# A change to a kernel

A Trainium2 kernel in Tile. Each change is traced through the code before it is run; then its result is given, and at the end why.

## The inputs

From the reference program:

~~~python
D_MODEL = 1024
BATCH = 1
SEQ = 1024
DEPTH = 1
DA_HEADS = 8
DA_HEAD_DIM = 64
DA_V_DIM = 2 * DA_HEAD_DIM
DA_QK_WIDTH = DA_HEADS * 2 * DA_HEAD_DIM
DA_V_WIDTH = DA_HEADS * DA_V_DIM
DA_Q_BLOCK = 128
SSD_D_INNER = 2 * D_MODEL
SSD_HEAD_DIM = 64
SSD_HEADS = SSD_D_INNER // SSD_HEAD_DIM
SSD_GROUPS = 4
SSD_HEADS_PER_GROUP = SSD_HEADS // SSD_GROUPS
SSD_D_STATE = 128
SSD_BC_WIDTH = SSD_GROUPS * SSD_D_STATE
SSD_XBC_WIDTH = SSD_D_INNER + 2 * SSD_BC_WIDTH
SSD_CONV = 4
SSD_CHUNK = 256
DT_MIN = 0.001
DT_MAX = 0.1
N_BRANCHES = 2
IN_SPLITS = (DA_QK_WIDTH, DA_QK_WIDTH, DA_V_WIDTH, SSD_D_INNER, SSD_XBC_WIDTH, SSD_HEADS, N_BRANCHES * D_MODEL)
IN_WIDTH = sum(IN_SPLITS)
PEER_N_KEYS = 128
PEER_N_EXPERTS = PEER_N_KEYS * PEER_N_KEYS
PEER_HEADS = 8
PEER_TOPK = 16
PEER_QUERY_DIM = 256
PEER_HALF_DIM = PEER_QUERY_DIM // 2
PEER_TOKEN_BLOCK = 512
ALPHA = (2 * DEPTH) ** 0.25
BETA = (8 * DEPTH) ** -0.25
EPS = 1e-5
~~~

The reference program's inputs, by name, type and shape:

~~~text
x: float32 [1, 1024, 1024]
c: float32 [1, 1024]
w_ada: float32 [1, 1024, 6144]
b_ada: float32 [1, 6144]
w_in: float32 [1, 1024, 10272]
conv_w: float32 [1, 4, 3072]
conv_b: float32 [1, 3072]
dt_bias: float32 [1, 32]
a_log: float32 [1, 32]
d_skip: float32 [1, 32]
ssd_norm_w: float32 [1, 2048]
lambda_q1: float32 [1, 64]
lambda_k1: float32 [1, 64]
lambda_q2: float32 [1, 64]
lambda_k2: float32 [1, 64]
da_subln_w: float32 [1, 128]
w_attn_branch: float32 [1, 1024, 1024]
w_ssd_branch: float32 [1, 2048, 1024]
w_out: float32 [1, 1024, 1024]
ln1_g: float32 [1, 1024]
ln1_b: float32 [1, 1024]
peer_w_query: float32 [1, 1024, 2048]
peer_sub_keys: float32 [1, 2, 128, 128]
peer_u: float32 [1, 16384, 1024]
peer_v: float32 [1, 16384, 1024]
ln2_g: float32 [1, 1024]
ln2_b: float32 [1, 1024]
~~~

## The kernel

This version passes the check below. Parts that the changes do not touch are left out, as marked.

~~~python
import math
from collections import deque
from contextlib import ExitStack
from itertools import chain, islice
from types import SimpleNamespace
import concourse.bass as bass
import concourse.tile as tile
from concourse import mybir
from concourse.masks import make_identity
F32 = mybir.dt.float32
F32R = mybir.dt.float32r
I32 = mybir.dt.int32
BF16 = mybir.dt.bfloat16
U32 = mybir.dt.uint32
AF = mybir.ActivationFunctionType
ALU = mybir.AluOpType
AX = mybir.AxisListType
P = 128
D = 1024
T = 1024
TH = 512
KD = 8
HEADS = 8
GROUPS = 4
NSEL = 128
NCAND = 50
ALPHA = 2.0 ** 0.25
EPS = 1e-5
LAMBDA_INIT = 0.8 - 0.6 * math.exp(0.0)
BIG = 1.0e30
ROW_LEN = [16 // (i + 1) for i in range(8)]
ROW_OFF = [sum(ROW_LEN[:i]) for i in range(8)]
def bcast_rows(ap, offset, n, parts=P):
    return bass.AP(tensor=ap.tensor, offset=ap.offset + offset, ap=[[0, parts], [1, n]])
PACED = mybir.EngineType.DVE, mybir.EngineType.SP
class Block:
    n_two = 15
    n_four = 5
    n_row = 7
    n_row2 = 6
    ahead = 1000000
    ratio = 0.55
    ratio1 = 0.5
    ratio2 = 0.35
    lag = 6, 2
    few = 1, 1
    banks = {"pj0": 1, "pj1": 1, "ms": 3, "S": 3}
    def __init__(self, ctx, tc, a, out):
        self.tc, self.nc, self.a, self.out = tc, tc.nc, a, out
        self.ctx = ctx
    def setup(self):
        nc, tc, a, ctx = self.nc, self.tc, self.a, self.ctx
        self.dr = ctx.enter_context(tc.tile_pool(name="dr", bufs=1, space=bass.MemoryType.DRAM))
        self.ps = ctx.enter_context(tc.tile_pool(name="ps", bufs=2, space=bass.MemoryType.PSUM))
        cp, dr = self.cp, self.dr
        self.silu_c()
        self.ident = cp.tile([P, P], F32, name="ident")
        make_identity(nc, self.ident)
        self.ones = cp.tile([P, 1], F32, name="ones")
        nc.vector.memset(self.ones, 1.0)
        self.sel_last = cp.tile([P, P], F32, name="sel_last")
        nc.vector.memset(self.sel_last, 1.0)
        nc.gpsimd.affine_select(
            self.sel_last, self.sel_last, pattern=[[0, P]], compare_op=ALU.is_ge, fill=0.0,
            base=-(P - 1), channel_multiplier=1,
        )
        self.dist = cp.tile([P, T], F32, name="dist")
        nc.gpsimd.iota(
            self.dist, pattern=[[-1, T]], base=896, channel_multiplier=1,
            allow_small_or_imprecise_dtypes=True,
        )
        nc.gpsimd.affine_select(
            self.dist, self.dist, pattern=[[-1, T]], compare_op=ALU.is_ge, fill=BIG,
            base=896, channel_multiplier=1,
        )
        self.tri = cp.tile([P, 384], F32, name="tri")
        nc.vector.memset(self.tri, 1.0)
        for lo in (0, 256):
            nc.gpsimd.affine_select(
                self.tri[:, lo : lo + P], self.tri[:, lo : lo + P], pattern=[[1, P]],
                compare_op=ALU.is_ge, fill=0.0, base=0, channel_multiplier=-1,
            )
        self.iota_c = cp.tile([P, NCAND], F32, name="iota_c")
        nc.gpsimd.iota(
            self.iota_c, pattern=[[1, NCAND]], base=0, channel_multiplier=0,
            allow_small_or_imprecise_dtypes=True,
        )
        self.mod_d = dr.tile([24, P], F32, name="mod_d")
        self.cum_d = dr.tile([2, 32, TH], F32, name="cum_d")
        self.kT_d = dr.tile([HEADS, P, TH], F32, name="kT_d")
        self.v_d = dr.tile([HEADS, P, 4, P], F32, name="v_d")
        self.state_d = dr.tile([GROUPS, P, 512], F32, name="state_d")
        self.m_d = dr.tile([2, P, KD, TH], F32, name="m_d")
        self.b_d = dr.tile([2, P, KD, TH], F32, name="b_d")
        self.x1_d = dr.tile([T, D], F32, name="x1_d")
        self.h2_d = dr.tile([T, D], F32, name="h2_d")
        self.sc_d = dr.tile([8, P, 16, P], F32, name="sc_d")
        self.h2s_d = [dr.tile([P, KD, TH - P * self.few[0]], F32R, name=f"h2s_d{i}") for i in range(2)]
        self.g_d = {
            hb * 4 + t: dr.tile([P * P * P, 1], F32, name=f"g_d{hb * 4 + t}")
            for hb in range(2) for t in range(self.few[hb], 4)
        }
    def parameters(self):
        nc, a, cp = self.nc, self.a, self.cp
        def put(dst, src):
            i = nc.sync.dma_start(dst, src)
            self.behind(i.ins, self.after[i.ins.engine])
        def load(name, shape, src):
            t = cp.tile(shape, F32, name=name)
            put(t, src)
            return t
        conv_w = load("conv_w", [P, 24, 4], a["conv_w"])
        conv_b = load("conv_b", [P, 24], a["conv_b"])
        self.ln1 = load("ln1", [P, 2, KD], a["ln1"])
        self.norm_w = load("norm_w", [P, 16], a["norm_w"])
        subln = load("subln", [P, 1], a["subln"])
        dt_bias = load("dt_bias", [32, 1], a["dt_bias"])
        a_log = load("a_log", [32, 1], a["a_log"])
        self.dt_bias = dt_bias
        self.keysT = load("keysT", [P, 2, P], a["keysT"])
        self.conv_w, self.conv_b = conv_w, conv_b
        nc.vector.tensor_scalar_mul(conv_w, conv_w, 0.5)
        nc.vector.tensor_scalar_mul(conv_b, conv_b, 0.5)
        self.subln = cp.tile([P, 1], F32, name="sublns")
        nc.vector.tensor_scalar_mul(self.subln, subln, 1.0 - LAMBDA_INIT)
        self.dskip = cp.tile([P, 16], F32, name="dskip")
        ds = a["d_skip"]
        for hf in range(2):
            put(
                self.dskip[hf * 64 : hf * 64 + 64, :],
                bass.AP(tensor=ds.tensor, offset=ds.offset + hf, ap=[[0, 64], [2, 16]]),
            )
        self.neg_a = cp.tile([32, 1], F32, name="neg_a")
        nc.scalar.activation(self.neg_a, a_log, AF.Exp)
        nc.vector.tensor_scalar_mul(self.neg_a, self.neg_a, -1.0)
        lq = self.gp.tile([P, 4, 64], F32, name="lq", tag="val")
        for i in range(4):
            put(lq[:, i, :], bcast_rows(a["lambdas"], i * 64, 64))
        lp = self.gp.tile([P, 2, 64], F32, name="lp", tag="top")
        nc.vector.tensor_tensor(lp, lq[:, 0:2, :], lq[:, 2:4, :], op=ALU.mult)
        ls = cp.tile([P, 2], F32, name="ls")
        nc.vector.tensor_reduce(ls, lp, axis=AX.X, op=ALU.add)
        nc.scalar.activation(ls, ls, AF.Exp)
        self.neg_lam = cp.tile([P, 1], F32, name="neg_lam")
        nc.vector.scalar_tensor_tensor(
            self.neg_lam, ls[:, 1:2], -LAMBDA_INIT, ls[:, 0:1], op0=ALU.add, op1=ALU.subtract
        )
        self.halo = cp.tile([P, 24, 3], F32, name="halo")
        nc.vector.memset(self.halo, 0.0)
        self.iota_p = cp.tile([P, 1], F32, name="iota_p")
        nc.gpsimd.iota(
            self.iota_p, pattern=[[0, 1]], base=0, channel_multiplier=1,
            allow_small_or_imprecise_dtypes=True,
        )
    def psum(self, name, tag=None):
        if tag is None:
            self.turn ^= 1
            tag = f"pj{self.turn}"
        return self.ps.tile([P, 512], F32, name=name, tag=tag, bufs=self.banks[tag])
    def two(self, name, shape=(P, 512), dtype=F32):
        return self.mp.tile(list(shape), dtype, name=name, tag="two", bufs=self.n_two)
    def four(self, name, shape=(P, 1024), dtype=F32):
        return self.mp.tile(list(shape), dtype, name=name, tag="four", bufs=self.n_four)
    def wsplit(self, src, kk=KD, scale=None, cols=P, after=None):
        nc, wp = self.nc, self.wp
        raw = wp.tile([P, kk, P], F32, name="wraw", tag="wraw", bufs=3)
        hi = wp.tile([P, kk, P], F32R, name="whi", tag="whi", bufs=2)
        lo = wp.tile([P, kk, P], F32R, name="wlo", tag="wlo", bufs=2)
        if cols < P:
            nc.vector.memset(raw, 0.0)
        nc.sync.dma_start(raw[:, :, :cols], src)
        if scale is None:
            nc.scalar.copy(hi, raw)
            i = nc.vector.tensor_tensor(lo, raw, hi.bitcast(F32), op=ALU.subtract)
        else:
            nc.scalar.activation(hi, raw, AF.Copy, scale=scale)
            i = nc.vector.scalar_tensor_tensor(
                lo, raw, scale, hi.bitcast(F32), op0=ALU.mult, op1=ALU.subtract
            )
        if after:
            self.behind(i.ins, after)
        return hi, lo
    def rsqrt(self, x, pool, name):
        nc = self.nc
        y, t = [pool.tile(list(x.shape), F32, name=name + c, tag=name + c, bufs=2) for c in "yt"]
        nc.vector.tensor_scalar(
            y.bitcast(I32), x.bitcast(I32), -0.5, 1597463007.0, op0=ALU.mult, op1=ALU.add
        )
        for _ in range(3):
            nc.vector.tensor_tensor(t, y, y, op=ALU.mult)
            nc.vector.scalar_tensor_tensor(t, t, -0.5, x, op0=ALU.mult, op1=ALU.mult)
            nc.vector.scalar_tensor_tensor(y, t, 1.5, y, op0=ALU.add, op1=ALU.mult)
        return y
    def split(self, hi, lo, src):
        nc = self.nc
        nc.scalar.copy(hi, src)
        nc.vector.tensor_tensor(lo, src, hi.bitcast(F32), op=ALU.subtract)
    def proj(self, w, r, name, kk=KD, ps=None):
        ps = self.psum(name) if ps is None else ps
        self.projs([w], r, [ps], kk)
        return ps
    def parts(self, w, r, name):
        ps = self.psum(name)
        for k in (0, 3, 6):
            self.projs([w], r, [ps], ks=range(k, min(k + 3, KD)))
            if k < 6:
                yield 1.9
        return ps
    def projs(self, ws, r, pss, kk=KD, ks=None):
        first = True
        for k in ks or range(kk):
            for w, ps in zip(ws, pss):
                for n, (x, y) in enumerate(((0, 0), (0, 1), (1, 0))):
                    i = self.nc.tensor.matmul(
                        ps, w[x][:, k, :], r[y][:, k, :], start=k + n == 0, stop=k == kk - 1 and n == 2
# ... lines 216 to 221 left out
    def behind(self, ins, name):
        self.tc.add_manual_dep(
            ins, name,
            mybir.DependencyInfo(mybir.DependencyClass.NoSync, mybir.DependencyReason.DATA),
            reason="order",
        )
    def turned(self, ps, src, inline=False):
        for tt in range(4):
            sl = slice(tt * P, tt * P + P)
            i = self.nc.tensor.transpose(ps[:, sl], src[:, sl], self.ident)
            if inline:
                self.behind(i.ins, self.last)
                self.last = i.ins.name
        return ps
    def silu_c(self):
        nc = self.nc
        self.b_col = self.cp.tile([P, 48], F32, name="b_col")
        self.acc = self.cp.tile([P, 48, 2], F32, name="mod_acc")
        self.mod = self.cp.tile([P, 48], F32, name="mod")
        c, th = self.row("c_row"), self.row("c_th")
        nc.scalar.dma_start(c, bcast_rows(self.a["c"], 0, D))
        nc.scalar.dma_start(self.b_col, self.a["b_col"])
# ... lines 244 to 247 left out
        for i, tag in enumerate(("cand", "ci")):
            self.cs.append(self.gp.tile([P, 512], F32, name="cs", tag=tag, bufs=1))
            sl = slice(i * 512, i * 512 + 512)
            nc.vector.scalar_tensor_tensor(self.cs[i], th[:, sl], 1.0, c[:, sl], op0=ALU.add, op1=ALU.mult)
    def modulation(self, b):
        nc = self.nc
        w = self.row("wada")
        load = nc.sync.dma_start(w, self.a["w_adaT"][b])
        for i, cs in enumerate(self.cs):
            wi = w[:, i * 512 : i * 512 + 512]
            nc.vector.scalar_tensor_tensor(
# ... lines 259 to 265 left out
    def modulation_rest(self):
        for b in range(16, 48):
            self.modulation(b)
            yield 3
        nc = self.nc
        ps = self.psum("ps_mod2", tag="ms")
        nc.tensor.transpose(ps[:24, :P], self.mod[:, 24:48], self.ident)
        t = self.row("modl")[:24, :P]
        nc.vector.tensor_copy(t, ps[:24, :P])
        nc.sync.dma_start(self.mod_d, t)
        m = self.cp.tile([P, 24], F32, name="mod2")
        nc.vector.tensor_copy(m[:, 0:8], self.mod[:, 16:24])
        nc.vector.tensor_tensor(m[:, 16:24], self.ln1[:, 0, :], self.mod[:, 32:40], op=ALU.mult)
        nc.vector.tensor_tensor(m[:, 8:16], self.ln1[:, 1, :], self.mod[:, 32:40], op=ALU.mult)
        nc.vector.tensor_tensor(m[:, 8:16], m[:, 8:16], self.mod[:, 24:32], op=ALU.add)
        self.mod2 = m
    def clear(self):
        z = self.row("zero")
        self.nc.vector.memset(z, 0.0)
        for g in self.g_d.values():
            v = g.rearrange("(c p a b) o -> c p a (b o)", c=8, p=P, b=D)
            for c in range(8):
                self.nc.sync.dma_start(v[c], z.unsqueeze(1).to_broadcast([P, 2, D]))
                yield 6.0
        self.cleared = True
    def row(self, name):
        if self.dp and name == "grow":
            return self.dp.tile([P, D], F32, name=name, tag="row2", bufs=self.n_row2)
        return self.gp.tile([P, D], F32, name=name, tag="row", bufs=self.n_row)
    def hidden(self, hb):
        nc, a = self.nc, self.a
        hi = self.bp.tile([P, KD, TH], F32R, name="hhi", tag="hhi")
        lo = self.bp.tile([P, KD, TH], F32R, name="hlo", tag="hlo")
        for k in range(KD):
            x, h = self.two("xT"), self.two("hT")
            loads = [nc.sync.dma_start(x, a["xT"][k * P : k * P + P, hb * TH : hb * TH + TH])]
            if not hb:
                loads += [self.modulation(k), self.modulation(8 + k)]
                for i in loads:
                    if self.after:
                        self.behind(i.ins, self.after[i.ins.engine])
                    self.after = {i.ins.engine: i.ins.name}
            nc.scalar.activation(
                h, x, AF.Identity, scale=self.mod[:, 8 + k : 9 + k], bias=self.mod[:, k : k + 1]
            )
            if hb:
                nc.vector.tensor_copy(hi[:, k, :], h)
            else:
                nc.scalar.copy(hi[:, k, :], h)
            eng = nc.vector if hb else nc.gpsimd
            eng.tensor_tensor(lo[:, k, :], h, hi[:, k, :].bitcast(F32), op=ALU.subtract)
        return hi, lo
    def qkv(self, hb, h, hT, out):
        nc, a = self.nc, self.a
        q, k, v = self.two("q"), self.two("k"), self.two("v", (P, 4, P))
        if hb + h:
            nc.scalar.copy(q, (yield from self.parts(self.wsplit(a["w_in"][h]), hT, "ps_q")))
            yield 1.4
            nc.scalar.copy(k, (yield from self.parts(self.wsplit(a["w_in"][8 + h]), hT, "ps_k")))
        else:
            pss = [self.psum("ps_q"), self.psum("ps_k")]
            self.projs([self.wsplit(a["w_in"][0]), self.wsplit(a["w_in"][8])], hT, pss)
            nc.scalar.copy(q, pss[0])
            nc.scalar.copy(k, pss[1])
        ks, vs = [k], [v]
        if hb:
            k0, v0 = self.two("k0"), self.two("v0", (P, 4, P))
            nc.sync.dma_start(k0, self.kT_d[h])
            nc.sync.dma_start(v0, self.v_d[h])
            ks, vs = [k0, k], [v0, v]
        out.append((q, ks, vs))
        yield 1.4 if hb + h else 10.4
        vT = self.two("vT")
        nc.scalar.copy(vT, (yield from self.parts(self.wsplit(a["w_in"][16 + h]), hT, "ps_vT")))
        yield 1.4
        nc.scalar.copy(v.rearrange("p a b -> p (a b)"), self.turned(self.psum("ps_v", tag="ms"), vT))
        if hb == 0:
            nc.scalar.dma_start(self.kT_d[h], k)
            nc.scalar.dma_start(self.v_d[h], v)
        yield 0.5
    def head(self, hb, h, big, qkv):
        hd = SimpleNamespace(hb=hb, big=big)
        hd.q, hd.ks, hd.vs = qkv
        hd.bias = self.four("bias")
        c_lo = 896 - (hb * 512 + 384)
        self.nc.scalar.mul(hd.bias[:, c_lo:], self.dist[:, c_lo:], -8.0 * 2.0 ** (-(h + 1)))
        hd.on = self.two("on", (P, 4, P))
        hd.ms = self.mp.tile([P, 4], F32, name="att_m", tag="att_m", bufs=2)
        return hd
    def att_scores(self, u, j):
# ... lines 356 to 358 left out
        if j == 0:
            u.e, u.st = [], self.mp.tile([P, 10], F32, name="att_s", tag="att_s", bufs=6)
# ... lines 361 to 388 left out
    def att_turn(self, u):
        nc = self.nc
        u.aT = self.four("aT", (P, 8, P))
        for k0 in range(0, u.nk, 4):
            kn = min(4, u.nk - k0)
            ps = self.psum("ps_aT", tag="ms")
            for kt in range(kn):
                nc.tensor.transpose(
                    ps[:, kt * P : kt * P + P], u.e[0][:, (k0 + kt) * P : (k0 + kt + 1) * P], self.ident
                )
            nc.scalar.copy(u.aT[:, k0 : k0 + kn, :].rearrange("p a b -> p (a b)"), ps[:, : kn * P])
    def att_values(self, u):
        nc, hd = self.nc, u.hd
        av = self.psum("ps_av", tag="ms")
        for kt in range(u.nk):
            nc.tensor.matmul(
                av[:, :P], u.aT[:, kt, :], hd.vs[kt // 4][:, kt % 4, :], start=kt == 0, stop=kt == u.nk - 1
            )
        sq = self.mp.tile([P, P], F32, name="att_q", tag="att_q", bufs=2)
        nc.scalar.activation(
            sq, av[:, :P], AF.Square, scale=u.st[:, 4:5], accum_out=hd.ms[:, u.qt : u.qt + 1]
        )
        nc.scalar.mul(hd.on[:, u.qt, :], av[:, :P], u.st[:, 4:5])
    def att_norm(self, hd):
        nc, ms, on = self.nc, hd.ms, hd.on
        nc.vector.tensor_scalar(ms, ms, 1.0 / P, EPS, op0=ALU.mult, op1=ALU.add)
        rs = self.rsqrt(ms, self.mp, "att")
        nc.vector.tensor_tensor(on, on, rs.unsqueeze(2).to_broadcast([P, 4, P]), op=ALU.mult)
    def att_out(self, hd):
        ps = self.psum("ps_oT", tag="ms")
        for qt in range(4):
            self.nc.tensor.transpose(ps[:, qt * P : qt * P + P], hd.on[:, qt, :], self.ident)
        self.split(*hd.big, ps)
    def attention(self, hb, hT, heads, big, start):
        fill, prev, done = iter(()), None, None
        def more(n=1):
            for x in islice(fill, n):
                yield x
# ... lines 427 to 464 left out
    def bigs(self, n):
        return [
            [self.bp.tile([P, TH], F32R, name=x, tag=x, bufs=b) for x, b in (("bighi", 8), ("biglo", 9))]
            for _ in range(n)
        ]
    def held(self, tag):
        return self.bp.tile([P, TH], F32, name="held", tag=tag, bufs=8 if tag == "bighi" else 9)
    def join(self, big):
        return _Cat(big, 0), _Cat(big, 1)
    def attn_out(self, hb, hT, big):
        nc, a = self.nc, self.a
        for oc in range(KD):
            th = self.gate_of(64 + oc, hT)
            ps = self.proj(self.wsplit(a["w_attn"][oc], scale=self.subln), self.join(big), "ps_b")
            nc.vector.scalar_tensor_tensor(th, th, 1.0, ps, op0=ALU.add, op1=ALU.mult)
            nc.scalar.dma_start(self.m_d[hb, :, oc, :], th)
            yield 10.5
    def gate_of(self, blk, hT):
        ps = self.proj(self.wsplit(self.a["w_in"][blk]), hT, "ps_g")
        th = self.two("th")
        self.nc.scalar.activation(th, ps, AF.Tanh, scale=0.5)
        return th
    def ssd_dt(self, hb, hT):
        nc, a = self.nc, self.a
        ps = yield from self.parts(self.wsplit(a["w_dt"], cols=32), hT, "ps_dt")
# ... lines 490 to 512 left out
    def ssd_decays(self, hb, x, cum):
        nc, mp = self.nc, self.mp
        ps = self.psum("ps_dtT", tag="ms")
# ... lines 516 to 522 left out
        tok = mp.tile([P, 2, 4, 32], F32, name="dt_tok", tag="dt_tok")
        nc.vector.tensor_copy(tok.rearrange("p a b c -> p (a b c)"), ps[:, :256])
        dt_tok, cum_tok = tok[:, 0], tok[:, 1]
        ps = self.psum("ps_end", tag="ms")
# ... lines 527 to 530 left out
        ends = mp.tile([P, 2, 32], F32, name="ends", tag="ends")
        nc.vector.tensor_copy(ends.rearrange("p a b -> p (a b)"), ps[:, :64])
        dec = mp.tile([P, 4, 32], F32, name="dec", tag="dec")
# ... lines 534 to 539 left out
    def ssd_start(self, hb, hT, out):
        x, cum = yield from self.ssd_dt(hb, hT)
        yield 1.4
        bT = yield from self.conv(hb, 16, hT)
        yield 1.4
        out.append(self.ssd_decays(hb, x, cum))
        out += [bT, (yield from self.conv(hb, 20, hT))]
        yield 1.4
    def conv(self, hb, blk, hT):
        nc, a = self.nc, self.a
        ps = yield from self.parts(self.wsplit(a["w_in"][40 + blk]), hT, "ps_x")
        raw = self.mp.tile([P, TH + 3], F32, name="raw", tag="raw", bufs=2)
# ... lines 552 to 583 left out
        ps = self.psum("ps_bt", tag="ms")
# ... lines 585 to 653 left out
    def ssd_pair(self, heads):
        yp = self.psum("ps_y", tag="S")
        for half, mm in enumerate(heads):
            for i, (o, n, l, r) in enumerate(mm):
                self.nc.tensor.matmul(
                    yp[half * 64 : half * 64 + 64, o : o + n], l, r, start=i == 0, stop=i == len(mm) - 1,
                    skip_group_check=True,
                )
        return yp
    def gate_z(self, blk, hT, th):
        nc = self.nc
        ps = self.proj(self.wsplit(self.a["w_in"][24 + blk]), hT, "ps_z")
        nc.scalar.activation(th, ps, AF.Tanh, scale=0.5)
        nc.vector.scalar_tensor_tensor(th, th, 1.0, ps, op0=ALU.add, op1=ALU.mult)
    def ssd_gate(self, blk, xT, yp, y, zz):
        nc = self.nc
        nc.vector.scalar_tensor_tensor(
            y, xT, self.dskip[:, blk : blk + 1], yp, op0=ALU.mult, op1=ALU.add
        )
        nc.vector.scalar_tensor_tensor(y, y, 0.5, zz, op0=ALU.mult, op1=ALU.mult)
        nc.scalar.activation(zz, y, AF.Square)
    def ssd_squares(self, yq, ssq, pr):
        nc = self.nc
        ps = self.psum("ps_sq", tag="ms")
        for tt in range(4):
            nc.tensor.matmul(
                ps[:, tt : tt + 1], yq[:, tt * P : tt * P + P], self.ones, start=True, stop=True
            )
        nc.vector.tensor_copy(ssq[:, :, pr], ps[:, 0:4])
    def ssd(self, hb, hT, dts, bc, xT):
        big = []
        for g in range(GROUPS):
# ... lines 686 to 691 left out
            ssq = self.mp.tile([P, 4, 4], F32, name="ssq", tag="ssq", bufs=2)
# ... lines 693 to 722 left out
    def ssd_norm(self, g, ys, ssq):
        nc, mp = self.nc, self.mp
        r = mp.tile([P, 4], F32, name="ssd_r", tag="ssd_r", bufs=2)
        nc.vector.tensor_reduce(r, ssq, axis=AX.X, op=ALU.add)
# ... lines 727 to 743 left out
        ms = []
# ... lines 745 to 767 left out
    def merged(self):
        nc = self.nc
        big = self.bigs(KD)
        for (hi, lo), m in zip(big, self.ms):
            nc.scalar.activation(hi, m, AF.Copy, scale=0.5)
            nc.vector.scalar_tensor_tensor(lo, m, 0.5, hi.bitcast(F32), op0=ALU.mult, op1=ALU.subtract)
        return big
    def moments(self, vs, pool, name, nb=2):
        nc, n = self.nc, len(vs)
        ag = pool.tile([P, n, 2], F32, name=name + "g", tag=name + "g", bufs=2)
        for i, v in enumerate(vs):
            bn = pool.tile([P, nb, 6], F32, name=name + "s", tag=name + "s", bufs=max(n, 2))
            for c in range(nb):
                nc.vector.bn_stats(bn[:, c, :], v[:, c * D // nb : (c + 1) * D // nb])
            nc.vector.bn_aggr(ag[:, i, :], bn.rearrange("p a b -> p (a b)"))
        var = pool.tile([P, n], F32, name=name + "v", tag=name + "v", bufs=2)
        nc.vector.tensor_scalar_add(var, ag[:, :, 1], EPS)
        return ag[:, :, 0], self.rsqrt(var, pool, name)
    def post_norm(self, hb, mg, fill):
# ... lines 787 to 811 left out
        off = mp.tile([P, 4], F32, name="ln1o", tag="ln1o", bufs=2)
# ... lines 813 to 854 left out
    def rows_out(self, hb):
        nc = self.nc
        v, rows = self.late
        for tt in range(4):
            sl = slice(hb * TH + tt * P, hb * TH + tt * P + P)
            nc.vector.tensor_tensor(v[tt], v[tt], rows[0], op=ALU.mult)
            nc.vector.tensor_tensor(v[tt], v[tt], rows[1], op=ALU.add)
            nc.sync.dma_start(self.x1_d[sl, :], v[tt])
            if tt < self.few[hb]:
                h2 = self.row("h2")
                nc.vector.tensor_tensor(h2, v[tt], rows[2], op=ALU.mult)
                nc.vector.tensor_tensor(h2, h2, rows[3], op=ALU.add)
                nc.sync.dma_start(self.h2_d[sl, :], h2)
            yield
    def first_half(self):
        n = TH - P * self.few[0]
        r = []
        for part, nm in enumerate(("hhi", "hlo")):
            t = self.bp.tile([P, KD, TH], F32R, name=nm, tag=nm)
            self.nc.gpsimd.dma_start(t[:, :, :n], self.h2s_d[part])
            r.append(t[:, :, :n])
        return r
    def top16(self, val, idx, src, work):
        nc = self.nc
        nc.vector.max(val[:, 0:8], src)
        nc.vector.max_index(idx[:, 0:8], val[:, 0:8], src)
        nc.vector.match_replace(work, val[:, 0:8], src, -3.0e38)
        nc.vector.max(val[:, 8:16], work)
        nc.vector.max_index(idx[:, 8:16], val[:, 8:16], work)
    def scores(self, hb, hT):
# ... lines 885 to 887 left out
        for hj in range(17):
            if hj >= 2:
                next(rows, None)
            new = {0: (0, 1), 1: (), 16: ()}.get(hj, (hj,))
            ps = [self.psum("ps_pq") for _ in new]
            self.projs([self.wsplit(a["w_query"][n], after=copies[-2]) for n in new], hT, ps)
            for x in ps:
                q.append(self.two("pq"))
                copies.append(nc.vector.tensor_copy(q[-1], x).ins.name)
            if hj:
                ps = self.psum("ps_sc", tag="ms")
                for tt in range(4):
                    i = nc.tensor.matmul(
                        ps[:, tt * P : tt * P + P], q[hj - 1][:, tt * P : tt * P + P],
                        self.keysT[:, (hj - 1) % 2, :], start=True, stop=True,
                    )
                    if tt == 0:
# ... lines 905 to 908 left out
                nc.scalar.dma_start(
                    self.sc_d[hb * 4 : hb * 4 + 4, :, hj - 1, :].rearrange("t p k -> p t k"), s
                )
            yield 6.0
    def route(self, tile_no):
        nc, gp = self.nc, self.gp
        self.in_route = True
        small = lambda name, dt=F32, b=1: gp.tile([P, 8, 2, 16], dt, name=name, tag=name, bufs=b)
        val, idx, fi = small("val"), small("idx", U32), small("fi")
        for half in range(2):
            s = self.row("scr").rearrange("p (a b) -> p a b", a=8)
            nc.sync.dma_start(s, self.sc_d[tile_no, :, half * 8 : half * 8 + 8, :])
            for i in range(8):
                hj = half * 8 + i
                w = gp.tile([P, P], F32, name="tkw", tag="tkw", bufs=2)
# ... lines 924 to 929 left out
        cand, ci = [
            gp.tile([P, 512], F32, name=x, tag=x, bufs=1)[:, : 8 * NCAND].rearrange("p (a b) -> p a b", a=8)
            for x in ("cand", "ci")
        ]
        for dst, s in ((cand, val), (ci, fi)):
            for i in range(8):
                n = ROW_LEN[i]
                nc.vector.tensor_tensor(
                    dst[:, :, ROW_OFF[i] : ROW_OFF[i] + n], s[:, :, 1, 0:n],
                    s[:, :, 0, i : i + 1].to_broadcast([P, 8, n]), op=ALU.add,
                )
            nc.vector.tensor_tensor(
                dst[:, :, 42:50], s[:, :, 0, 8:16], s[:, :, 1, 0:1].to_broadcast([P, 8, 8]), op=ALU.add
            )
        yield 2.0
        top = gp.tile([P, 8, 16], F32, name="top", tag="top", bufs=1)
        pos = gp.tile([P, 8, 16], U32, name="pos", tag="pos", bufs=1)
        for h in range(8):
            w = gp.tile([P, P], F32, name="tkw", tag="tkw", bufs=2)
            self.top16(top[:, h, :], pos[:, h, :], cand[:, h, :], w[:, :NCAND])
        yield 4.0
        fpos = gp.tile([P, 8, 16], F32, name="fpos", tag="fpos", bufs=1)
        nc.vector.tensor_copy(fpos.rearrange("p a b -> p (a b)"), pos.rearrange("p a b -> p (a b)"))
        fe = gp.tile([P, 8, 16], F32, name="fe", tag="fe", bufs=1)
        for h in range(8):
            oh = self.row("oh")[:, : 16 * NCAND].rearrange("p (a b) -> p a b", a=16)
            nc.vector.tensor_tensor(
                oh, fpos[:, h, :].unsqueeze(2).to_broadcast([P, 16, NCAND]),
                self.iota_c.unsqueeze(1).to_broadcast([P, 16, NCAND]), op=ALU.is_equal,
            )
            nc.vector.tensor_tensor(
                oh, oh, ci[:, h, :].unsqueeze(1).to_broadcast([P, 16, NCAND]), op=ALU.mult
            )
            nc.vector.tensor_reduce(fe[:, h, :], oh, axis=AX.X, op=ALU.add)
            yield 2.5
        g = gp.tile([P, 8, 16], F32, name="g", tag="g", bufs=5)
        nc.vector.tensor_tensor(g, top, top[:, :, 0:1].to_broadcast([P, 8, 16]), op=ALU.subtract)
        nc.scalar.activation(g, g, AF.Exp)
        sm = gp.tile([P, 8], F32, name="gsum", tag="gsum", bufs=1)
        nc.vector.tensor_reduce(sm, g, axis=AX.X, op=ALU.add)
        nc.vector.reciprocal(sm, sm)
        nc.vector.tensor_tensor(g, g, sm.unsqueeze(2).to_broadcast([P, 8, 16]), op=ALU.mult)
        self.in_route = False
        self.routed = fe.rearrange("p a b -> p (a b)"), g.rearrange("p a b -> p (a b)")
    def gathered(self, tile_no):
        nc, a, gp = self.nc, self.a, self.gp
        yield from self.route(tile_no)
        fe, g = self.routed
        ei = gp.tile([P, NSEL], I32, name="ei", tag="ei", bufs=2)
        nc.vector.tensor_copy(ei, fe)
        t0 = tile_no * P
        h2 = self.row("gh2")
        nc.sync.dma_start(h2, self.h2_d[t0 : t0 + P, :])
        act = gp.tile([P, NSEL], F32, name="act", tag="act", bufs=2)
        for k in range(NSEL):
            u = self.gather(a["peer_u"], ei, k)
            nc.vector.scalar_tensor_tensor(
                u, u, 1.0, h2, op0=ALU.mult, op1=ALU.mult, accum_out=act[:, k : k + 1]
            )
            yield 1.2
        nc.scalar.activation(act, act, AF.Gelu)
        nc.vector.tensor_tensor(act, act, g, op=ALU.mult)
        y = self.row("gy")
        for k in range(NSEL):
            v = self.gather(a["peer_v"], ei, k)
            if k == 0:
                nc.vector.tensor_scalar(y, v, act[:, k : k + 1], None, op0=ALU.mult)
            else:
                nc.vector.scalar_tensor_tensor(y, v, act[:, k : k + 1], y, op0=ALU.mult, op1=ALU.add)
            yield 1.2
        self.finish(t0, y)
    def gather(self, table, ei, k):
        r = self.row("grow")
        self.nc.gpsimd.indirect_dma_start(
            out=r, out_offset=None, in_=table,
            in_offset=bass.IndirectOffsetOnAxis(ap=ei[:, k : k + 1], axis=0),
        )
        return r
    def finish(self, t0, y, src=None):
        nc, a = self.nc, self.a
        x1, rows = self.row("gx1"), []
        nc.sync.dma_start(x1, self.x1_d[t0 : t0 + P, :])
        for r, off in ((self.mod_d, 2 * D), (a["ln2_g"], 0), (a["ln2_b"], 0)):
            rows.append(self.row("gr2"))
            nc.sync.dma_start(rows[-1], bcast_rows(r, off, D))
        if src is None:
            nc.vector.tensor_tensor(y, y, rows[0], op=ALU.mult)
        else:
            for c, ps in enumerate(src):
                cs = slice(c * 512, c * 512 + 512)
                nc.vector.tensor_tensor(y[:, cs], ps, rows[0][:, cs], op=ALU.mult)
        nc.vector.scalar_tensor_tensor(y, x1, ALPHA, y, op0=ALU.mult, op1=ALU.add)
        mean, rs = self.moments([y], self.gp, "ln2")
        nc.vector.scalar_tensor_tensor(y, y, mean, rows[1], op0=ALU.subtract, op1=ALU.mult)
        nc.vector.scalar_tensor_tensor(y, y, rs, rows[2], op0=ALU.mult, op1=ALU.add)
        nc.sync.dma_start(self.out[t0 : t0 + P, :], y)
    def spread(self, hb):
        nc, gp = self.nc, self.gp
        todo = []
        for t in range(4 * hb + self.few[hb], 4 * hb + 4):
            yield from self.route(t)
            fe, g = self.routed
            nc.vector.tensor_scalar(fe, fe, 128.0, self.iota_p, op0=ALU.mult, op1=ALU.add)
            at = gp.tile([P, NSEL], I32, name="at", tag="at", bufs=4)
            nc.vector.tensor_copy(at, fe)
            todo.append((self.g_d[t], at, g))
        self.scattering = True
        for k in range(NSEL):
            for dst, at, g in todo:
                nc.gpsimd.indirect_dma_start(
                    out=dst, out_offset=bass.IndirectOffsetOnAxis(ap=at[:, k : k + 1], axis=0),
                    in_=g[:, k : k + 1], in_offset=None, compute_op=ALU.add,
                )
            yield 1.5
        self.scattering = False
    def dense(self, hb, r):
        nc, a, dp = self.nc, self.a, self.dp
        tiles = range(hb * 4 + self.few[hb], hb * 4 + 4)
        n = P * len(tiles)
        acc = [
            self.psum("ps_v", tag=t) for t in ("S", "S", "S", "ms", "ms", "ms")[: 2 * len(tiles)]
        ]
        prev = None
        for e in range(P + 1):
            if e < P:
                ps = self.psum("ps_u")
                self.proj(self.wsplit(a["peer_uT"][e]), r, "ps_u", ps=ps[:, :n])
                if e % 8 == 0:
                    gt = dp.tile([P, len(tiles), 8, P], F32, name="gl", tag="gl", bufs=2)
                    for i, t in enumerate(tiles):
                        g = self.g_d[t].rearrange("(k p t) o -> p k (t o)", p=P, t=P)
                        nc.sync.dma_start(gt[:, i], g[:, e : e + 8, :])
                t = dp.tile([P, n], F32, name="act_t", tag="act_t", bufs=3)
                nc.scalar.activation(t, ps[:, :n], AF.Gelu)
                tv = t.rearrange("p (i t) -> p i t", t=P)
                nc.vector.tensor_tensor(tv, tv, gt[:, :, e % 8, :], op=ALU.mult)
                w = [dp.tile([P, n], F32R, name=x, tag=x, bufs=2) for x in ("ehi", "elo")]
                self.split(w[0], w[1], t)
                yield n / 512 * 5.2
            if prev:
                v = self.wsplit(a["peer_v"][(e - 1) * P : e * P, :].rearrange("p (k c) -> p k c", k=KD))
                for tt in range(len(tiles)):
                    for x, y in ((0, 0), (0, 1), (1, 0)):
                        for c in range(2):
                            nc.tensor.matmul(
                                acc[2 * tt + c], prev[x][:, tt * P : tt * P + P],
                                v[y].rearrange("p k c -> p (k c)")[:, c * 512 : c * 512 + 512],
                                start=e == 1 and x + y == 0, stop=e == P and x == 1,
                            )
                yield n / 512 * 5.2
            prev = w
        for i, t in enumerate(tiles):
            self.finish(t * P, self.row("dy"), src=acc[2 * i : 2 * i + 2])
            yield 1.0
    def main(self):
        hT = self.hidden(0)
        self.parameters()
        self.side.extend([self.modulation_rest(), self.clear()])
        yield 10.0
        heads = []
        for hb in range(2):
            if not hb:
                yield from self.qkv(hb, 0, hT, heads)
            big, start = self.bigs(KD), []
            yield from self.attention(hb, hT, heads, big, start)
            dts, *bc = start
            xT = []
            for b in range(4):
                xT.append((yield from self.conv(hb, b, hT)))
                if b == 0:
                    self.att_out(self.last_head)
                yield 1.4
            yield from self.attn_out(hb, hT, big)
            yield from self.ssd(hb, hT, dts, bc, xT)
            if hb == 0:
                while self.mod2 is None:
                    self.step()
            heads, fill = [], iter(())
            big = self.merged()
            if hb == 0:
                hT = self.hidden(1)
                fill = chain(*[self.qkv(1, h, hT, heads) for h in range(2)])
                yield 10.0
            else:
                self.h1x = self.first_half()
            yield from self.post_norm(hb, big, fill)
            yield from self.scores(hb, self.h2T)
            if hb == 0:
                self.plan(0)
    def step(self):
        insts = self.nc.cur_bb.bb.instructions
        n = len(insts)
        cost = 0.0
        if self.urgent:
            x = next(self.urgent, None)
            if x is None:
                self.urgent = None
            else:
                cost = x
        if self.side and (self.scattering or not self.urgent):
            x = next(self.side[0], None)
            if x is None:
                self.side.popleft()
            else:
                cost += x
        for i in insts[n:]:
            if self.after.get(i.engine):
                self.behind(i, self.after[i.engine])
            if i.engine == mybir.EngineType.Pool:
                if self.pool:
                    self.behind(i, self.pool)
                self.pool = i.name
        return max(cost, 0.6)
    def drive(self, gen, ratio, lag):
        credit, last = 0.0, deque()
        while True:
            insts = self.nc.cur_bb.bb.instructions
            n = len(insts)
            with self.tc.high_priority(offset=self.ahead):
                cost = next(gen, None)
            if cost is None:
                self.after = {}
                return
            last.append({i.engine: i.name for i in insts[n:] if i.engine in PACED})
            if len(last) > lag:
                self.after.update(last.popleft())
            credit += cost * ratio
            while credit > 0 and (self.side or self.urgent):
                credit -= self.step()
            if not self.side and not self.urgent:
                credit = 0.0
    def plan(self, hb):
        while self.in_route or not self.cleared:
            self.step()
        self.urgent = self.spread(hb)
        self.side += [self.gathered(4 * hb + t) for t in range(self.few[hb])]
    def run(self):
        tc = self.tc
        self.cp = self.ctx.enter_context(tc.tile_pool(name="cp", bufs=1))
        self.side = deque()
        self.in_route = False
        self.after, self.last, self.pool = {}, None, None
        self.mod2, self.cleared = None, False
        self.turn, self.dp, self.urgent, self.scattering = 0, None, None, False
        with ExitStack() as c:
            self.gp = c.enter_context(tc.tile_pool(name="gp", bufs=1))
            with tc.high_priority(offset=self.ahead):
                self.setup()
            self.bp = c.enter_context(tc.tile_pool(name="bp", bufs=1))
            self.wp = c.enter_context(tc.tile_pool(name="wp", bufs=1))
            with tc.tile_pool(name="mp", bufs=1) as self.mp:
                self.drive(self.main(), self.ratio, self.lag[0])
                while self.urgent:
                    self.step()
            with tc.tile_pool(name="dp", bufs=1) as self.dp:
                self.plan(1)
                self.drive(self.dense(0, self.h1x), self.ratio1, self.lag[1])
                while self.urgent:
                    self.step()
                self.drive(self.dense(1, self.h2x), self.ratio2, self.lag[1])
                while self.side:
                    self.step()
class _Cat:
    def __init__(self, pairs, i, first=0):
        self.t = [p[i][:, first:] for p in pairs]
    def __getitem__(self, key):
        s, k, c = key
        return self.t[k][s, c]
def layout(i):
    import numpy as np
    def blocks(w):
        k, n = w.shape
        return w.reshape(k // P, P, n // P, P).transpose(2, 1, 0, 3)
    g = {k: np.asarray(v)[0] for k, v in i.items()}
    w_in = g["w_in"]
    main = np.concatenate([w_in[:, :8192], w_in[:, 8224:]], axis=1)
    w_ssd = g["w_ssd_branch"]
    o = {
# ... lines 1208 to 1224 left out
        "w_out": blocks(g["w_out"]),
        "ln1": np.stack([g["ln1_g"].reshape(KD, P).T, g["ln1_b"].reshape(KD, P).T], axis=1),
        "ln1_g": g["ln1_g"],
        "ln1_b": g["ln1_b"],
# ... lines 1229 to 1237 left out
def kernel(**inputs):
# ... lines 1239 to 1241 left out
    arrays, args = {}, {}
    for name, v in layout(inputs).items():
        arrays[f"in_{name}"] = v
        args[name] = nc.dram_tensor(f"in_{name}", v.shape, mybir.dt.from_np(v.dtype), kind="ExternalInput").ap()
    out = nc.dram_tensor("out_0", (T, D), F32, kind="ExternalOutput").ap()
# ... lines 1247 to 1251 left out
~~~

## The check

Each version is built for the chip and then run in the instruction-level simulator with its race detector on. The run must end, and the outputs must be finite and agree with the reference within bounds. A version can fail by a data race, a semaphore race, a deadlock, NaN or inf, wrong values, a read of memory that it has not written, or a refusal by the build. The simulator fills memory that was never written with NaN and refuses most reads of bytes that still belong to an earlier tile. Tile gives a tile its slot at its first write; tiles of one tag take their slots in the order in which the code first writes them, while other ready work may be reordered; a deadlock over slots is found when the kernel is built.

## Change 1, to the kernel above

~~~diff
--- before.py
+++ after.py
@@ -34,15 +34,16 @@
     return bass.AP(tensor=ap.tensor, offset=ap.offset + offset, ap=[[0, parts], [1, n]])
 PACED = mybir.EngineType.DVE, mybir.EngineType.SP
 class Block:
-    n_two = 15
+    n_two = 13
     n_four = 5
     n_row = 7
-    n_row2 = 6
+    n_row2 = 5
     ahead = 1000000
     ratio = 0.55
     ratio1 = 0.5
     ratio2 = 0.35
     lag = 6, 2
+    behind_by = 4
     few = 1, 1
     banks = {"pj0": 1, "pj1": 1, "ms": 3, "S": 3}
     def __init__(self, ctx, tc, a, out):
@@ -80,9 +81,9 @@
                 self.tri[:, lo : lo + P], self.tri[:, lo : lo + P], pattern=[[1, P]],
                 compare_op=ALU.is_ge, fill=0.0, base=0, channel_multiplier=-1,
             )
-        self.iota_c = cp.tile([P, NCAND], F32, name="iota_c")
+        self.iota_c = cp.tile([P, P], F32, name="iota_c")
         nc.gpsimd.iota(
-            self.iota_c, pattern=[[1, NCAND]], base=0, channel_multiplier=0,
+            self.iota_c, pattern=[[1, P]], base=0, channel_multiplier=0,
             allow_small_or_imprecise_dtypes=True,
         )
         self.mod_d = dr.tile([24, P], F32, name="mod_d")
@@ -97,7 +98,7 @@
         self.sc_d = dr.tile([8, P, 16, P], F32, name="sc_d")
         self.h2s_d = [dr.tile([P, KD, TH - P * self.few[0]], F32R, name=f"h2s_d{i}") for i in range(2)]
         self.g_d = {
-            hb * 4 + t: dr.tile([P * P * P, 1], F32, name=f"g_d{hb * 4 + t}")
+            hb * 4 + t: dr.tile([P, 16, P, 8], F32, name=f"g_d{hb * 4 + t}")
             for hb in range(2) for t in range(self.few[hb], 4)
         }
     def parameters(self):
@@ -147,11 +148,6 @@
         )
         self.halo = cp.tile([P, 24, 3], F32, name="halo")
         nc.vector.memset(self.halo, 0.0)
-        self.iota_p = cp.tile([P, 1], F32, name="iota_p")
-        nc.gpsimd.iota(
-            self.iota_p, pattern=[[0, 1]], base=0, channel_multiplier=1,
-            allow_small_or_imprecise_dtypes=True,
-        )
     def psum(self, name, tag=None):
         if tag is None:
             self.turn ^= 1
@@ -279,15 +275,6 @@
         nc.vector.tensor_tensor(m[:, 8:16], self.ln1[:, 1, :], self.mod[:, 32:40], op=ALU.mult)
         nc.vector.tensor_tensor(m[:, 8:16], m[:, 8:16], self.mod[:, 24:32], op=ALU.add)
         self.mod2 = m
-    def clear(self):
-        z = self.row("zero")
-        self.nc.vector.memset(z, 0.0)
-        for g in self.g_d.values():
-            v = g.rearrange("(c p a b) o -> c p a (b o)", c=8, p=P, b=D)
-            for c in range(8):
-                self.nc.sync.dma_start(v[c], z.unsqueeze(1).to_broadcast([P, 2, D]))
-                yield 6.0
-        self.cleared = True
     def row(self, name):
         if self.dp and name == "grow":
             return self.dp.tile([P, D], F32, name=name, tag="row2", bufs=self.n_row2)
@@ -912,7 +899,6 @@
             yield 6.0
     def route(self, tile_no):
         nc, gp = self.nc, self.gp
-        self.in_route = True
         small = lambda name, dt=F32, b=1: gp.tile([P, 8, 2, 16], dt, name=name, tag=name, bufs=b)
         val, idx, fi = small("val"), small("idx", U32), small("fi")
         for half in range(2):
@@ -955,28 +941,24 @@
             oh = self.row("oh")[:, : 16 * NCAND].rearrange("p (a b) -> p a b", a=16)
             nc.vector.tensor_tensor(
                 oh, fpos[:, h, :].unsqueeze(2).to_broadcast([P, 16, NCAND]),
-                self.iota_c.unsqueeze(1).to_broadcast([P, 16, NCAND]), op=ALU.is_equal,
+                self.iota_c[:, :NCAND].unsqueeze(1).to_broadcast([P, 16, NCAND]), op=ALU.is_equal,
             )
             nc.vector.tensor_tensor(
                 oh, oh, ci[:, h, :].unsqueeze(1).to_broadcast([P, 16, NCAND]), op=ALU.mult
             )
             nc.vector.tensor_reduce(fe[:, h, :], oh, axis=AX.X, op=ALU.add)
             yield 2.5
-        g = gp.tile([P, 8, 16], F32, name="g", tag="g", bufs=5)
+        g = gp.tile([P, 8, 16], F32, name="g", tag="g", bufs=3)
         nc.vector.tensor_tensor(g, top, top[:, :, 0:1].to_broadcast([P, 8, 16]), op=ALU.subtract)
         nc.scalar.activation(g, g, AF.Exp)
         sm = gp.tile([P, 8], F32, name="gsum", tag="gsum", bufs=1)
         nc.vector.tensor_reduce(sm, g, axis=AX.X, op=ALU.add)
         nc.vector.reciprocal(sm, sm)
         nc.vector.tensor_tensor(g, g, sm.unsqueeze(2).to_broadcast([P, 8, 16]), op=ALU.mult)
-        self.in_route = False
         self.routed = fe.rearrange("p a b -> p (a b)"), g.rearrange("p a b -> p (a b)")
     def gathered(self, tile_no):
         nc, a, gp = self.nc, self.a, self.gp
-        yield from self.route(tile_no)
-        fe, g = self.routed
-        ei = gp.tile([P, NSEL], I32, name="ei", tag="ei", bufs=2)
-        nc.vector.tensor_copy(ei, fe)
+        ei, g = self.picked[tile_no]
         t0 = tile_no * P
         h2 = self.row("gh2")
         nc.sync.dma_start(h2, self.h2_d[t0 : t0 + P, :])
@@ -1023,25 +1005,56 @@
         nc.vector.scalar_tensor_tensor(y, y, mean, rows[1], op0=ALU.subtract, op1=ALU.mult)
         nc.vector.scalar_tensor_tensor(y, y, rs, rows[2], op0=ALU.mult, op1=ALU.add)
         nc.sync.dma_start(self.out[t0 : t0 + P, :], y)
-    def spread(self, hb):
+    def routing(self, hb):
         nc, gp = self.nc, self.gp
-        todo = []
-        for t in range(4 * hb + self.few[hb], 4 * hb + 4):
+        for t in range(4 * hb, 4 * hb + 4):
             yield from self.route(t)
             fe, g = self.routed
-            nc.vector.tensor_scalar(fe, fe, 128.0, self.iota_p, op0=ALU.mult, op1=ALU.add)
-            at = gp.tile([P, NSEL], I32, name="at", tag="at", bufs=4)
-            nc.vector.tensor_copy(at, fe)
-            todo.append((self.g_d[t], at, g))
-        self.scattering = True
-        for k in range(NSEL):
-            for dst, at, g in todo:
-                nc.gpsimd.indirect_dma_start(
-                    out=dst, out_offset=bass.IndirectOffsetOnAxis(ap=at[:, k : k + 1], axis=0),
-                    in_=g[:, k : k + 1], in_offset=None, compute_op=ALU.add,
+            if t < 4 * hb + self.few[hb]:
+                ei = gp.tile([P, NSEL], I32, name="ei", tag="ei", bufs=2)
+                nc.vector.tensor_copy(ei, fe)
+                self.picked[t] = ei, g
+                self.side.append(self.gathered(t))
+            else:
+                yield from self.spread(t, fe, g)
+    def spread(self, t, fe, g):
+        nc, gp = self.nc, self.gp
+        keys = self.row("keys")[:, : 2 * P].rearrange("p (a b) -> p a b", a=2)
+        nc.vector.tensor_scalar(keys[:, 0], fe, 1.0 / 128, -127.0 / 256, op0=ALU.mult, op1=ALU.add)
+        nc.vector.tensor_scalar(keys[:, 0], keys[:, 0], 8388608.0, 8388608.0, op0=ALU.add, op1=ALU.subtract)
+        nc.vector.scalar_tensor_tensor(keys[:, 1], keys[:, 0], -128.0, fe, op0=ALU.mult, op1=ALU.add)
+        ps = self.psum("ps_key", tag="ms")
+        for i, x in enumerate((keys[:, 0], keys[:, 1], g)):
+            self.inline(nc.tensor.transpose, ps[:, i * P : i * P + P], x, self.ident)
+        at = gp.tile([P, 3, P], F32, name="at", tag="at", bufs=1)
+        nc.scalar.copy(at.rearrange("p a b -> p (a b)"), ps[:, : 3 * P])
+        yield 2.0
+        ready = deque()
+        for k in range(P + self.behind_by):
+            if k < P:
+                first, second = [gp.tile([P, P], F32, name=x, tag=x, bufs=self.behind_by + 1) for x in ("first_k", "second_k")]
+                nc.vector.tensor_scalar(
+                    first, self.iota_c, at[:, 0, k : k + 1], at[:, 2, k : k + 1], op0=ALU.is_equal, op1=ALU.mult
                 )
-            yield 1.5
-        self.scattering = False
+                nc.vector.tensor_scalar(second, self.iota_c, at[:, 1, k : k + 1], None, op0=ALU.is_equal)
+                ready.append((first, second))
+            if k >= self.behind_by:
+                n = k - self.behind_by
+                if n % 4 == 0:
+                    ps = self.psum("ps_gate", tag="ms")
+                first, second = ready.popleft()
+                self.inline(nc.tensor.matmul, ps[:, n % 4 * P : n % 4 * P + P], second, first, start=True, stop=True)
+                if n % 8 == 0:
+                    gs = self.row("gs").rearrange("p (i t) -> p t i", t=8)
+                if n % 4 == 3:
+                    nc.scalar.copy(gs[:, n % 8 - 3 : n % 8 + 1, :], ps.rearrange("p (t i) -> p t i", t=4))
+                if n % 8 == 7:
+                    nc.scalar.dma_start(self.g_d[t][:, n // 8], gs.rearrange("p t i -> p i t"))
+            if k % 2:
+                yield 1.0
+    def inline(self, op, *args, **kw):
+        with self.tc.high_priority(offset=self.ahead):
+            return op(*args, **kw)
     def dense(self, hb, r):
         nc, a, dp = self.nc, self.a, self.dp
         tiles = range(hb * 4 + self.few[hb], hb * 4 + 4)
@@ -1055,13 +1068,12 @@
                 ps = self.psum("ps_u")
                 self.proj(self.wsplit(a["peer_uT"][e]), r, "ps_u", ps=ps[:, :n])
                 if e % 8 == 0:
-                    gt = dp.tile([P, len(tiles), 8, P], F32, name="gl", tag="gl", bufs=2)
+                    gt = dp.tile([P, len(tiles) * 16, 8, 8], F32, name="gl", tag="gl", bufs=2)
                     for i, t in enumerate(tiles):
-                        g = self.g_d[t].rearrange("(k p t) o -> p k (t o)", p=P, t=P)
-                        nc.sync.dma_start(gt[:, i], g[:, e : e + 8, :])
+                        nc.sync.dma_start(gt[:, i * 16 : i * 16 + 16], self.g_d[t][:, :, e : e + 8, :])
                 t = dp.tile([P, n], F32, name="act_t", tag="act_t", bufs=3)
                 nc.scalar.activation(t, ps[:, :n], AF.Gelu)
-                tv = t.rearrange("p (i t) -> p i t", t=P)
+                tv = t.rearrange("p (i t) -> p i t", t=8)
                 nc.vector.tensor_tensor(tv, tv, gt[:, :, e % 8, :], op=ALU.mult)
                 w = [dp.tile([P, n], F32R, name=x, tag=x, bufs=2) for x in ("ehi", "elo")]
                 self.split(w[0], w[1], t)
@@ -1084,7 +1096,7 @@
     def main(self):
         hT = self.hidden(0)
         self.parameters()
-        self.side.extend([self.modulation_rest(), self.clear()])
+        self.side.append(self.modulation_rest())
         yield 10.0
         heads = []
         for hb in range(2):
@@ -1126,7 +1138,7 @@
                 self.urgent = None
             else:
                 cost = x
-        if self.side and (self.scattering or not self.urgent):
+        if self.side:
             x = next(self.side[0], None)
             if x is None:
                 self.side.popleft()
@@ -1159,18 +1171,16 @@
             if not self.side and not self.urgent:
                 credit = 0.0
     def plan(self, hb):
-        while self.in_route or not self.cleared:
+        while self.urgent:
             self.step()
-        self.urgent = self.spread(hb)
-        self.side += [self.gathered(4 * hb + t) for t in range(self.few[hb])]
+        self.urgent = self.routing(hb)
     def run(self):
         tc = self.tc
         self.cp = self.ctx.enter_context(tc.tile_pool(name="cp", bufs=1))
         self.side = deque()
-        self.in_route = False
         self.after, self.last, self.pool = {}, None, None
-        self.mod2, self.cleared = None, False
-        self.turn, self.dp, self.urgent, self.scattering = 0, None, None, False
+        self.mod2, self.picked = None, {}
+        self.turn, self.dp, self.urgent = 0, None, None
         with ExitStack() as c:
             self.gp = c.enter_context(tc.tile_pool(name="gp", bufs=1))
             with tc.high_priority(offset=self.ahead):
~~~

### Trace

1. The diff in order.
- `n_two` 15→13, `n_row2` 6→5, new `behind_by = 4`.
- `iota_c` becomes [P,128]; `iota_p` and `clear` go.
- `g_d[t]` becomes DRAM [128,16,128,8].
- Tag `g` goes to bufs 3; `gathered` reads `self.picked`.
- `routing` calls `route`, then `spread` for tiles 1–3 of each half.
- `spread` writes tag `row` (`keys`, `gs`), tag `at` (bufs 1), `first_k`/`second_k` (bufs 5 each) and PSUM tag `ms` (`ps_key`, `ps_gate`).
- `gl` becomes [P,48,8,8], and `tv` is split by 8.
- `clear` leaves the side list, `step` runs side work always, and `plan` drains `urgent`.

2. Is there space? In `gp`: `first_k` and `second_k` add 2·5·512 = 5120 B. `at` goes from 4·512 to 1536 B, which is −512, and `g` is −1024, so `gp` grows by about 3.5 KiB. `iota_c` adds 312 B of data. `mp` loses 2·2048 = 4096 B and `dp` loses 4096 B. `gl` stays at 3·16·64·4 = 12288 B per buffer. Both phases shrink or stay about level, so no overflow appears.

3. Is the gate layout right? `matmul(ps[...], second, first)` gives output partition = second key and column = first key, for token n. The old read `"(k p t) o -> p k (t o)"` put the minor key p on the partition and k = e, so the meaning matches. For n = 0..3, `ps` viewed as (t i) is copied to `gs[:, 0:4, :]`; n = 4..7 goes to 4:8. `gs` underneath is (i t), and its store is [128,128,8] into `g_d[t][:, n // 8]`. n = 127 stores block 15. Every element of `g_d` is written, so losing `clear` leaves nothing unwritten. `dense` reads `[:, :, e:e+8, :]` into 16 blocks, and `tv` [P,48,8] meets `gt[:, :, e % 8, :]` [P,48,8]. The shapes agree.

4. Are the new operands legal? The PE transposes read SBUF and write disjoint 128-column parts of one bank. Scalar reads PSUM and writes SBUF. The DVE scalars `at[:, 0, k:k+1]` are [P,1] fp32. Each `ps_gate` matmul is a complete group with `start=True, stop=True`, so a `first_mm` that clears the bank's bits spoils no open sum (the Trainium skill's PSUM page: only bits are cleared, not data). This closes.

5. Is the key split exact? With fe = 128a + b, the first line gives a + b/128 − 0.496, within half of a. Adding 8388608 rounds to an integer only at or above 2^23. For a = 0 and b = 0 the sum is 8388607.504, where fp32 spacing is 0.5, so it becomes 8388607.5 if the intermediate is rounded to fp32; the key is then −0.5. This happens for b up to about 31, and `is_equal` then finds no first key. Gates of experts 0..31 would be lost in the dense tiles. For a ≥ 1 the sum is above 2^23 and the split is exact. This is a numerical fault, limited to 32 of 16384 experts.

6. Which PSUM banks are free when `spread` runs? `banks` is pj0 1, pj1 1, ms 3, S 3, eight in all. During `main` with hb = 1, `routing(0)` shares `ms` with short-lived tiles (`ps_aT`, `ps_av`, `ps_oT`), each evacuated by a printed scalar or vector read, so `ps_key` and `ps_gate` can take turns. `run` drains `routing(0)` with `while self.urgent`, before `dense(0)` reads `g_d[1..3]`.

7. In `dense(0)`, `tiles` has 4 − 1 = 3 members, so `("S","S","S","ms","ms","ms")[:6]` takes all three `ms` banks. Their first writes are the matmuls at e = 1 (`start=e == 1 and x + y == 0`). Their last reads are in `finish(..., src=acc[2*i:2*i+2])`, after e = 128. All `ms` banks are therefore held from e = 1 to the end.

8. Does `routing(1)` reach `spread` inside that window? `plan(1)` sets it just before `drive(self.dense(0, ...), 0.5, ...)`. Each dense yield is 384/512·5.2 = 3.9, giving credit 1.95. There are 256 such yields, so about 500 credit in all. The printed yields of one `route` sum to 2 + 4 + 8·2.5 = 26 over 10 steps, and a side step adds at most a few units to each. Part of `route` is left out, but the printed top-16 loop is only two halves of eight. Two routes (tiles 4 and 5) fit well within 500, and not within the 1.95 credit before e = 1. So `spread(5)` is emitted mid-loop, with `ps_key` on `ms` written after the accumulators in code order.

9. Could it simply be delayed until `dense(0)` ends? `inline` gives high priority, which frees no bank. Delay alone would be harmless, since dense matmuls on pj0/pj1 and the accumulators can go ahead. The question is whether the release of `acc` depends on `spread(5)`. `finish` needs tag `row`: `dy`, `gx1` and three `gr2`. In `spread(5)`, `self.row("gs")` is also tag `row` (only `grow` moves to `row2`). It is first written by `nc.scalar.copy(gs..., ps...)`, which reads `ps_gate`, itself queued behind `ps_key` on `ms`.

10. The cycle follows. `gx1` and `gr2` of `finish` are later in tag `row` than the `gs` tiles of `spread(5)`, so they are first written after them. `gs` waits for `ps_gate`. `ps_gate` and `ps_key` wait for an `ms` bank. The `ms` banks wait for the reads in `finish`: `nc.vector.tensor_tensor(y[:, cs], ps, rows[0][:, cs], ...)` needs `rows[0]`, a `gr2` tile. Even seven `row` slots do not break this, as the order within the tag is fixed. The old `spread` used only SBUF and DRAM, so nothing in it waited on PSUM.

11. Remaining places: `picked[t]` is set before `self.side.append(self.gathered(t))`, so its read is safe. `ready` holds at most five pairs (append, then pop at k ≥ 4), equal to bufs 5. `n_two` = 13 cannot be fully counted, since its users include left-out code.

12. Weighing: the slot cycle of steps 7–10 arises from emission order, and slot cycles are found when the kernel is built, before any value is computed. The rounding fault of step 5 would show only in a run. The forecast is a deadlock over `ms` and `row` slots in `dense(0)`.

Verdict before the run: it deadlocks (chance of passing: 5 in 100).

### Result

The version deadlocked.

~~~text
DeadlockException: Deadlock detected!
Tile ps_key_22257 (needed by I-22258, InstMatmult from kernel.py::1057) is waiting for a slot of tag 'ms' of pool 'ps' (bufs=3); all of that tag's slots are held by ps_v_19961, ps_v_19962, ps_v_19963.
Tile grow_28618 (needed by I-28621, InstDMACopy from kernel.py::985) is waiting for a slot of tag 'row2' of pool 'dp' (bufs=5); all of that tag's slots are held by grow_28349, grow_28390, grow_28445, grow_28485, grow_28563.
Tile whi_32698 (needed by I-32701, InstTensorCopy from kernel.py::169) is waiting for a slot of tag 'whi' (without tag= or offset=, a tile's tag is its name) of pool 'wp' (bufs=2); all of that tag's slots are held by whi_32611, whi_32673.
Tile wraw_32796 (needed by I-32799, InstDMACopy from kernel.py::167) is waiting for a slot of tag 'wraw' (without tag= or offset=, a tile's tag is its name) of pool 'wp' (bufs=3); all of that tag's slots are held by wraw_32697, wraw_32734, wraw_32759.
If the tiles on a line above must be live at the same time, raise bufs= for their tag or give some of them another tag.
  line 1257, in kernel: with tile.TileContext(nc, schedule_with_timeline_sim=True) as tc, ExitStack() as ctx:
~~~

## Trying a fix

Steps 7–10 hold: ps_key_22257 at line 1057 needs tag ms (bufs=3), held by accumulators ps_v_19961 to ps_v_19963. Spread in the dense phase needs the short-lived pj banks, each gate bank filled and emptied between yields. Step 5's rounding constant is mended too.

~~~diff
--- before.py
+++ after.py
@@ -1022,7 +1022,8 @@
         keys = self.row("keys")[:, : 2 * P].rearrange("p (a b) -> p a b", a=2)
         nc.vector.tensor_scalar(keys[:, 0], fe, 1.0 / 128, -127.0 / 256, op0=ALU.mult, op1=ALU.add)
-        nc.vector.tensor_scalar(keys[:, 0], keys[:, 0], 8388608.0, 8388608.0, op0=ALU.add, op1=ALU.subtract)
+        nc.vector.tensor_scalar(keys[:, 0], keys[:, 0], 12582912.0, 12582912.0, op0=ALU.add, op1=ALU.subtract)
         nc.vector.scalar_tensor_tensor(keys[:, 1], keys[:, 0], -128.0, fe, op0=ALU.mult, op1=ALU.add)
-        ps = self.psum("ps_key", tag="ms")
+        tag = None if self.dp else "ms"
+        ps = self.psum("ps_key", tag=tag)
         for i, x in enumerate((keys[:, 0], keys[:, 1], g)):
             self.inline(nc.tensor.transpose, ps[:, i * P : i * P + P], x, self.ident)
@@ -1042,5 +1043,5 @@
                 n = k - self.behind_by
                 if n % 4 == 0:
-                    ps = self.psum("ps_gate", tag="ms")
+                    ps = self.psum("ps_gate", tag=tag)
                 first, second = ready.popleft()
                 self.inline(nc.tensor.matmul, ps[:, n % 4 * P : n % 4 * P + P], second, first, start=True, stop=True)
@@ -1051,6 +1052,6 @@
                 if n % 8 == 7:
                     nc.scalar.dma_start(self.g_d[t][:, n // 8], gs.rearrange("p t i -> p i t"))
-            if k % 2:
-                yield 1.0
+            if k % 4 == 3 or (k % 2 and not self.dp):
+                yield 2.0 if self.dp else 1.0
     def inline(self, op, *args, **kw):
         with self.tc.high_priority(offset=self.ahead):
~~~

In dense, ps_u is written and read before a yield, and with yields at k % 4 == 3 so is each gate bank. Every pj wait then points backward in the code, and no spread waits for acc. Banks stay at eight and main keeps its emission order. The new constant keeps sums where fp32 spacing is 1. The remaining risk is row pressure: finish takes five, gs and gh2 two, exactly seven; left-out code may add a hidden fault. Chance of passing: 82 in 100.

The patched version passed the check.

The run confirms that the patched version builds and passes in the simulator; it was not run on a chip. The patch cures the slot cycle and keeps the change. In the dense phase gate tiles take turns with `ps_u` on `pj0` and `pj1`, and four tokens are emitted per yield instead of two. The new constant follows from fp32 spacing, but no run tested it alone.

## Why change 1 failed

The rule is the one given under "The check": tiles of one tag are first written in code order. A tile must therefore not wait for one whose last read depends, even through another tag, on the waiting tile itself. Before the change, `spread` asked for no PSUM, so `dense` could hold all `ms` banks to its end. The message reports that `ps_key` waits for the banks of the accumulators. It names no `row` tile, so the return path through `gs` to `finish` is read from the printed code.

On a chip. The build stops while the instructions are being ordered, so no program exists and nothing reaches a chip.

The trace in hindsight. The forecast of a deadlock was right. Steps 7 to 10 decided it, and the run of the patched version agrees with them. Recounts agree: 3.9·0.5 = 1.95, 256 yields give about 499, the printed route yields sum to 26, and `gp` grows by 3584 bytes. Step 9's remark that delay alone would be harmless stands, since it sets aside the dependence that step 10 then finds. Step 8 rested partly on the left-out part of `route`.

Step 5's arithmetic holds for major key 0 and minor keys 0 to 31 if the intermediate is rounded to fp32. The patched version replaces the constant by 12582912, where the spacing is 1. The failing version stopped in the build and the patched one has the new constant.

To carry over. When side work interleaved with a long loop starts to use PSUM, check whether the loop's accumulators hold every bank of that tag, and whether their release depends on the side work, for example through a slot of another tag (here `row`) in which the side work comes first. If the side work shares short-lived banks instead, filling and emptying each one between two yields, on both sides, is one way to keep every wait for them pointing backward in the code.
